# A change to a kernel

A Trainium2 kernel in Tile. Each change is traced through the code before it is run; then its result is given, and at the end why.

## The inputs

From the reference program:

~~~python
D_MODEL = 2048
BATCH = 1
SEQ = 256
DEPTH = 2
GRID_W = 64
CTX_LEN = 256
ROPE_THETA = 10000.0
NORM_EPS = 1e-6
Q_BLOCK = 128
A_HEADS = 4
A_KV_HEADS = 2
A_HEAD_DIM = 128
A_WIDTH = A_HEADS * A_HEAD_DIM
A_KV_WIDTH = A_KV_HEADS * A_HEAD_DIM
LRU_WIDTH = 512
LRU_BLOCKS = 4
LRU_CONV = 4
LRU_C = 8.0
DN_HEADS = 4
DN_HEAD_DIM = 128
DN_WIDTH = DN_HEADS * DN_HEAD_DIM
DN_CONV = 4
DN_CHUNK = 64
MLA_HEADS = 4
MLA_Q_RANK = 384
MLA_KV_RANK = 256
MLA_NOPE = 128
MLA_ROPE = 64
MLA_V = 128
MLA_WIDTH = MLA_HEADS * MLA_V
MIX_WIDTH = A_WIDTH + LRU_WIDTH + DN_WIDTH + MLA_WIDTH
IN_SPLITS = (
    A_WIDTH, A_KV_WIDTH, A_KV_WIDTH, A_WIDTH,
    LRU_WIDTH, LRU_WIDTH,
    3 * DN_WIDTH, DN_WIDTH, 4 * DN_HEADS,
    MLA_Q_RANK, MLA_KV_RANK, MLA_ROPE, MLA_WIDTH,
)
IN_WIDTH = sum(IN_SPLITS)
kernel_name = 'hybrid_parallel_heads_dit_block'
~~~

The reference program's inputs, by name, type and shape:

~~~text
x: float32 [1, 256, 2048]
c: float32 [1, 2048]
ctx: float32 [1, 256, 2048]
c_ctx: float32 [2048]
norm_w: float32 [2, 2048]
w_ada: float32 [2, 2048, 6144]
b_ada: float32 [2, 6144]
w_in: float32 [2, 2048, 5840]
w_out: float32 [2, 2048, 2048]
attn_q_norm: float32 [2, 128]
attn_k_norm: float32 [2, 128]
lru_conv_w: float32 [2, 4, 512]
lru_conv_b: float32 [2, 512]
lru_w_a: float32 [2, 2, 4, 128, 128]
lru_b_a: float32 [2, 2, 512]
lru_w_x: float32 [2, 2, 4, 128, 128]
lru_b_x: float32 [2, 2, 512]
lru_lambda: float32 [2, 2, 512]
dn_conv_w: float32 [2, 4, 1536]
dn_a_log: float32 [2, 2, 4]
dn_dt_bias: float32 [2, 2, 4]
dn_norm_w: float32 [2, 128]
mla_q_norm: float32 [2, 384]
mla_kv_norm: float32 [2, 256]
mla_w_uq: float32 [2, 384, 768]
mla_w_ukv: float32 [2, 256, 1024]
mla_q_qk_norm: float32 [2, 192]
mla_k_qk_norm: float32 [2, 192]
~~~

## The kernel

This version passes the check below. Parts that the changes do not touch are left out, as marked.

~~~python
from contextlib import ExitStack
import numpy as np
import concourse.bass as bass
import concourse.tile as tile
from concourse import mybir
from concourse._compat import with_exitstack
F32 = mybir.dt.float32
F32R = mybir.dt.float32r
BF16 = mybir.dt.bfloat16
AF = mybir.ActivationFunctionType
ALU = mybir.AluOpType
AX = mybir.AxisListType
PSUM = bass.MemoryType.PSUM
LAYERS = 2
DM = 2048
KT = 16
T = 512
TC = 256
EPS = 1e-6
TILES = (
    [f"cq{h}" for h in range(4)] + [f"ck{h}" for h in range(4)] + [f"cv{h}" for h in range(4)]
    + [f"zc{h}" for h in range(4)] + [f"zd{h}" for h in range(4)] + [f"za{h}" for h in range(4)]
# ... lines 23 to 26 left out
TIDX = {n: i for i, n in enumerate(TILES)}
# ... lines 28 to 30 left out
PRM = {}
_n = 0
for _name, _w in (("b_ada", 48), ("norm_w", 16), ("qn_a", 1), ("kn_a", 1), ("lru_cw", 16), ("lru_cb", 4),
                  ("lru_ba", 8), ("lru_bx", 8), ("lru_lam", 8), ("dn_cw", 48), ("dn_nw", 1), ("mq", 3),
                  ("mkv", 2), ("mqn", 1), ("mqr", 1), ("mkn", 1), ("mkr", 1)):
    PRM[_name] = (_n, _n + _w)
    _n += _w
NPRM = _n
CST = {}
_n = 0
for _name, _w in (("ident", 128), ("triF", 128), ("triB", 128), ("sL", 128), ("sU", 128), ("ones", 32),
                  ("permA", 128), ("permD", 128), ("halves", 32)):
    CST[_name] = (_n, _n + _w)
    _n += _w
NCST = _n
def constants():
    f = np.float32
    c = np.zeros((128, NCST), f)
    def put(name, a):
        s, e = CST[name]
        c[: a.shape[0], s:e] = a.reshape(a.shape[0], -1)
# ... lines 52 to 59 left out
    for s in (32, 64):
        same = (i // s) == (j // s)
        ms.append((same & np.where((i // s) % 2 == 0, j <= i, j >= i)).astype(f))
        mo.append(((i // (2 * s) == j // (2 * s)) & ~same).astype(f))
    put("ones", np.ones((128, 32), f))
    def partner(d, half):
        blk = d // (2 * half)
        r = d % (2 * half)
        return blk * 2 * half + (r + half) % (2 * half)
# ... lines 69 to 84 left out
    rows, cols = (t // 64).astype(f), (t % 64).astype(f)
    def tables(dim, reps):
# ... lines 87 to 97 left out
        return np.tile(cs, (reps, 1)), np.tile(sn, (reps, 1))
    rope = np.stack([np.concatenate(tables(128, 1), 1), np.concatenate(tables(64, 2), 1)])
    return c, np.concatenate(ms + mo, 1), s4, rope
class Flow:
    def __init__(self):
        self.clock, self.count = 0.0, 0
        self.tasks, self.done = [], set()
    def spawn(self, gen, delay=0.0):
        self.count += 1
        self.tasks.append([self.clock + delay, self.count, gen, None])
    def mark(self, event):
        self.done.add(event)
    def ready(self):
        for t in self.tasks:
            if t[3] is not None and t[3] in self.done:
                t[0], t[3] = self.clock, None
        return sorted((t for t in self.tasks if t[3] is None), key=lambda t: t[:2])
    def advance(self, t):
        try:
            y = next(t[2])
        except StopIteration:
            self.tasks.remove(t)
            return
        if isinstance(y, str):
            t[3] = y
        else:
            t[0] = self.clock + y
    def run(self, main):
        wait, live = None, True
        while live or self.tasks:
            q = self.ready()
            if q and q[0][0] <= self.clock:
                self.advance(q[0])
                continue
            if wait in self.done:
                wait = None
            if live and wait is None:
                try:
                    wait = next(main)
                except StopIteration:
                    live = False
                continue
            assert q, (wait, [t[3] for t in self.tasks])
            self.clock = q[0][0]
class Block:
    def __init__(self, ctx, tc, io):
        self.tc, self.nc, self.io = tc, tc.nc, io
        self.flow = Flow()
        self.last_pe = self.last_load = self.last_pool = None
        self.sb = ctx.enter_context(tc.tile_pool(name="sb", bufs=1))
        self.ps = ctx.enter_context(tc.tile_pool(name="ps", bufs=1, space=PSUM))
        self.setup()
    BUFS = {
# ... lines 151 to 153 left out
    PBUFS = {"gm": 2, "px": 6}
    def st(self, shape, tag, dtype=F32, name=None):
        return self.sb.tile(shape, dtype, tag=tag, name=name or tag, bufs=self.BUFS.get(tag, 1))
    def pt(self, shape, tag="px"):
        return self.ps.tile(shape, F32, tag=tag, name=tag, bufs=self.PBUFS[tag])
    def one(self, shape, name, dtype=F32):
        return self.sb.tile(shape, dtype, tag=name, name=name, bufs=1)
    def in_order(self, ins, us):
        self.flow.clock += us
        if self.last_pe is not None:
            self.behind(ins.ins, self.last_pe, "TensorE order")
        self.last_pe = ins.ins.name
    def mm(self, out, lhsT, rhs, start=True, stop=True, us=None):
        n = 1
        for s in rhs.shape[1:]:
            n *= s
        passes = 1 if rhs.dtype == F32R else 4
        self.in_order(self.nc.tensor.matmul(out, lhsT=lhsT, rhs=rhs, start=start, stop=stop),
                      us or max(n, 128) * passes / 2400.0)
    def tr(self, out, in_, b=0):
        n = in_.shape[0]
        self.in_order(self.nc.tensor.transpose(out, in_, self.c["ident"][b:b + n, b:b + n]), 0.107)
    def act(self, out, in_, func=AF.Identity, scale=1.0, bias=0.0, **kw):
        if func == AF.Identity and isinstance(bias, float) and bias == 0.0 and isinstance(scale, float):
            func = AF.Copy
        self.nc.scalar.activation(out=out, in_=in_, func=func, scale=scale, bias=bias, **kw)
    def tt(self, out, a, b, op, eng=None):
        i = (eng or self.nc.vector).tensor_tensor(out=out, in0=a, in1=b, op=op)
        if eng is self.nc.gpsimd:
            self.pool(i)
    def stt(self, out, in0, scalar, in1, op0, op1):
        self.nc.vector.scalar_tensor_tensor(out=out, in0=in0, scalar=scalar, in1=in1, op0=op0, op1=op1)
    def ts(self, out, in0, s1, s2, op0, op1=None, eng=None):
        if op1 is None:
            i = (eng or self.nc.vector).tensor_scalar(out=out, in0=in0, scalar1=s1, scalar2=None, op0=op0)
        else:
            i = (eng or self.nc.vector).tensor_scalar(out=out, in0=in0, scalar1=s1, scalar2=s2, op0=op0, op1=op1)
        if eng is self.nc.gpsimd:
            self.pool(i)
    def load(self, out, in_):
        i = self.nc.sync.dma_start(out=out, in_=in_).ins
        if self.last_load is not None:
            self.behind(i, self.last_load, "load order")
        self.last_load = i.name
    def behind(self, i, name, why):
        self.tc.add_manual_dep(i, name, mybir.DependencyInfo(
            mybir.DependencyClass.NoSync, mybir.DependencyReason.DATA), reason=why)
    def pool(self, ins):
        if self.last_pool is not None:
            self.behind(ins.ins, self.last_pool, "Pool order")
        self.last_pool = ins.ins.name
    def hp(self):
        return self.tc.high_priority()
    def rsqrt(self, t, n):
        self.pool(self.nc.gpsimd.tensor_tensor(out=t, in0=t, in1=self.mhalf[:, :n], op=ALU.pow))
    def setup(self):
        nc, io = self.nc, self.io
# ... lines 211 to 220 left out
        self.prm = []
# ... lines 222 to 230 left out
        self.act(th, cc, AF.Tanh, scale=0.5)
        self.stt(th, th, 1.0, cc, ALU.add, ALU.mult)
        sil = self.one([128, 32], "csil")
        self.ts(sil, th, 0.5, None, ALU.mult)
        self.csil = sil.rearrange("p (v k) -> p v k", v=2)
        self.arow = self.one([128, 128], "arow")
        nc.vector.memset(self.arow, 0.0)
        self.mod = [self.one([128, 48, 2], f"mod{l}") for l in range(LAYERS)]
        self.modA = [self.one([128, 16, 2], f"modA{l}") for l in range(LAYERS)]
        self.sp = []
    def softplus(self, x, n, w):
        a, b, z, q = (w[:, i * n:i * n + n] for i in range(4))
        self.act(a, x, AF.Abs)
        self.act(a, a, AF.Exp, scale=-1.0)
        self.ts(b, a, 2.0, None, ALU.add)
        self.nc.vector.reciprocal(out=b, in_=b)
# ... lines 247 to 249 left out
        for k in range(17, 1, -2):
            self.stt(q, q, 1.0 / k, b, ALU.add, ALU.mult)
        self.stt(q, q, 1.0, z, ALU.add, ALU.mult)
        self.ts(a, x, 0.0, None, ALU.max)
        self.stt(q, q, 2.0, a, ALU.mult, ALU.add)
        return q
    def split(self, raw, hi, lo, eng=None):
        self.act(hi, raw)
        self.tt(lo, raw, hi.bitcast(F32), ALU.subtract, eng)
    def unit_list(self):
        io, out = self.io, []
        for l in range(LAYERS):
            for u in range(4):
                out += [io["w_in"][l, TIDX[name], u] for name in self.FIRST]
            for name in self.ORDER:
                out += [io["w_in"][l, TIDX[name], u] for u in range(4)]
            out += [io["w_out"][l, f, u] for f in range(KT) for u in range(4)]
        return iter(out)
    def weights(self):
        while len(self.ahead) < 3:
            src = next(self.units, None)
            if src is None:
                break
            with self.hp():
                raw = self.st([128, 512], "raw")
                self.load(raw, src)
                hi = self.st([128, 512], "hi", F32R)
                lo = self.st([128, 512], "lo", F32R)
                self.nunit += 1
                self.split(raw, hi, lo, self.nc.gpsimd if self.nunit % self.POOL == 0 else None)
            self.ahead.append((hi, lo))
        return self.ahead.pop(0)
    def mac(self, ps, hi, lo, kk, c):
        a, b = self.hs[kk]
        w = slice((kk % 4) * 128, (kk % 4) * 128 + 128)
        self.mm(ps[:, c], hi[:, w], a[:, c], start=(kk == 0), stop=False)
        self.mm(ps[:, c], hi[:, w], b[:, c], start=False, stop=False)
        self.mm(ps[:, c], lo[:, w], a[:, c], start=False, stop=(kk == KT - 1))
    def gemm(self, t0):
        ps = self.pt([128, T], "gm")
        for u in range(4):
            hi, lo = self.weights()
            for kk in range(4 * u, 4 * u + 4):
                self.mac(ps, hi, lo, kk, slice(t0, T))
                yield
        return ps
    def gemm_multi(self, names):
        pss = [self.pt([128, T]) for g in names]
        for u in range(4):
            yield f"h{u}"
            for name, ps in zip(names, pss):
                hi, lo = self.weights()
                for kk in range(4 * u, 4 * u + 4):
                    self.mac(ps, hi, lo, kk, slice(0, T))
                    yield
            self.flow.mark(f"m{u}")
        return pss
    def ada_pe(self, l, ch):
        ps = self.pt([128, 128], "gm")
        for k in range(KT):
            with self.hp():
                raw = self.st([128, 512], "r2" if k % 2 else "c2", name="araw")
                self.load(raw, self.io["w_ada"][l, ch, k])
            for j in range(4):
                self.mm(ps[32 * j:32 * j + 2, :], self.csil[:, :, k], raw[:, 128 * j:128 * j + 128],
                        start=(k == 0), stop=(k == KT - 1), us=0.07)
            yield 0.45
        for j in range(4):
            self.act(self.arow[32 * j:32 * j + 2, :], ps[32 * j:32 * j + 2, :])
        yield 1.5
        pb = self.pt([128, 128], "gm")
        self.tr(pb, self.arow)
        self.ada_fin(l, ch * 4, pb.rearrange("p (j r) -> p j r", j=4)[:, :, 0:2])
    def ada_fin(self, l, c0, pb):
        n, w = pb.shape[1:]
        bias = self.prm[l][0]["b_ada"][:, c0:c0 + n].unsqueeze(2).to_broadcast([128, n, w])
        self.tt(self.mod[l][:, c0:c0 + n, 0:w], pb, bias, ALU.add)
    def mod_a(self, l, j):
        s = slice(4 * j, 4 * j + 4)
        nw = self.prm[l][0]["norm_w"][:, s].unsqueeze(2).to_broadcast([128, 4, 2])
        self.ts(self.modA[l][:, s, :], self.mod[l][:, 16 + 4 * j:20 + 4 * j, :], 1.0, None, ALU.add)
        self.tt(self.modA[l][:, s, :], self.modA[l][:, s, :], nw, ALU.mult)
    def ada_bg(self, items):
        for n, (l, ch, w) in enumerate(items):
            nv = 2 if l == 0 or ch < 8 else 1
            c0 = ch * 4 + 2 * w
            pe = n % 4 in self.on_pe
            acc = [] if pe else [self.st([128, 256], "aacc") for _ in range(nv)]
            for k in range(KT):
                raw = self.st([128, 256], "araw")
                i = self.nc.sync.dma_start(out=raw, in_=self.io["w_ada"][l, ch, k, :, w * 256:w * 256 + 256])
                if k == 0:
                    self.behind(i.ins, self.last_load, "load order")
                acc.append(raw)
                if pe:
                    if k % 2:
                        yield 3.0
                        if k == 1:
                            ps = self.pt([128, 128])
                        for j in range(4):
                            self.mm(ps[32 * j:32 * j + 2, :], self.csil[:, :, k - 1 + j // 2],
                                    acc[k - 1 + j // 2][:, 128 * (j % 2):128 * (j % 2) + 128],
                                    start=(k == 1), stop=(k == KT - 1), us=0.07)
                    continue
                with self.tc.high_priority(-100):
                    for v in range(nv):
                        s = self.csil[:, v, k:k + 1]
                        if k == 0:
                            self.ts(acc[v], raw, s, None, ALU.mult)
                        else:
                            self.stt(acc[v], raw, s, acc[v], ALU.mult, ALU.add)
                if k % 2:
                    yield self.pace
            if pe:
                for j in range(4):
                    self.act(self.arow[32 * j:32 * j + 2, :], ps[32 * j:32 * j + 2, :])
                yield 1.5
                pb = self.pt([128, 128])
                self.tr(pb, self.arow)
                pb = pb.rearrange("p (k i r) -> p k i r", k=2, i=2)
                self.ada_fin(l, c0, pb[:, 0, :, 0:nv])
                m = self.mod[l][:, c0:c0 + 2, 0:nv]
                self.tt(m, pb[:, 1, :, 0:nv], m, ALU.add)
            else:
                yield 4.0
                pb = yield from self.colsum([a[:, 128 * i:128 * i + 128] for a in acc[:nv] for i in range(2)])
                self.ada_fin(l, c0, pb.rearrange("p (v i) r -> p i v r", i=2)[:, 0:2, 0:nv, 0])
            self.flow.mark(f"ada{l}.{ch}.{w}")
    on_pe = ()
    def colsum(self, parts, lhsT=None, j0=0):
        p = self.pt([128, 128])
        for j, x in enumerate(parts, j0):
            k = x.shape[0]
            self.mm(p[32 * j:32 * j + 32, :], (self.c["ones"] if lhsT is None else lhsT)[0:k, :], x, us=0.07)
        return (yield from self.turn(p, j0, len(parts)))
    def turn(self, p, j0, n):
        r = slice(32 * j0, 32 * (j0 + n))
        row = self.st([128, 128], "sr", name="sr")
        self.act(row[r, :], p[r, :])
        yield 1.0
        q = self.pt([128, 128])
        self.tr(q[:, r], row[r, :], 32 * j0)
        return q.rearrange("p (j r) -> p j r", j=4)
    def ssq(self, sq, tiles=range(4), kp=slice(0, 128), lhsT=None):
        return (yield from self.colsum([sq[kp, self.tok(t)] for t in tiles], lhsT, tiles[0]))
    def rows(self, r, n):
        R = self.st([128, 4, 2 * n], "sm", F32R, name="R")
        self.nc.vector.tensor_copy(out=R[:, :, 0:n], in_=r)
        self.tt(R[:, :, n:2 * n], r, R[:, :, 0:n].bitcast(F32), ALU.subtract)
        yield 1.0
        p = self.pt([128, T])
        for t in range(4):
            self.tr(p[0:2 * n, t * 128:t * 128 + 128], R[:, t, :].bitcast(F32))
        RT = self.st([4, T], "sq", F32R, name="RT")
        self.act(RT[0:2 * n, :], p[0:2 * n, :])
        yield 1.5
        return RT
    def bc(self, RT, n, i):
        p = self.pt([128, T])
        self.mm(p, self.sel[0:2 * n, i, :], RT[0:2 * n, :])
        return p
    def sq_add(self, k, x, us=0.7):
        if k == 0:
            self.sqsum = self.pt([128, 128])
        t = self.st([128, T], "t2", name="sqx")
        self.act(t, x, AF.Square)
        yield us
        for j in range(4):
            self.mm(self.sqsum[32 * j:32 * j + 32, :], self.c["ones"], t[:, self.tok(j)], start=(k == 0),
                    stop=(k == KT - 1), us=0.07)
    def rstd(self):
        pb = yield from self.turn(self.sqsum, 0, 4)
        r = self.st([128, 4, 1], "sm", name="rx")
        self.ts(r, pb[:, :, 0:1], 1.0 / DM, EPS, ALU.mult, ALU.add)
        self.rsqrt(r.rearrange("p a b -> p (a b)"), 4)
        yield 2.0
        RT = yield from self.rows(r.to_broadcast([128, 4, 2]), 2)
        p = self.bc(RT, 2, 0)
        self.rbc = self.st([128, T], "oo", name="rbc")
        self.act(self.rbc, p)
    def make_h(self, l, k):
        hi = self.st([128, T], "h", F32R, name="hhi")
        lo = self.st([128, T], "h", F32R, name="hlo")
        u = self.xk[k]
        for half, v in ((0, 1), (1, 0)):
            c = slice(half * TC, half * TC + TC)
            a, b = self.modA[l][:, k, v:v + 1], self.mod[l][:, k, v:v + 1]
            if k % 2:
                self.ts(u[:, c], u[:, c], a, b, ALU.mult, ALU.add)
            else:
                self.act(u[:, c], u[:, c], AF.Identity, scale=a, bias=b)
        self.split(u, hi, lo)
        self.hs.append((hi, lo))
    def start0(self):
        self.xk = []
        for k in range(KT):
            with self.hp():
                x = self.st([128, T], "q2" if k < 12 else "y", name="xk")
                self.load(x, self.io["xT"][k])
            self.xk.append(x)
        self.flow.spawn(self.norm0())
        for u in range(4):
            for ch in (u, 4 + u):
                yield from self.ada_pe(0, ch)
            self.flow.spawn(self.quarter0(u))
    def norm0(self):
        for k in range(KT):
            yield from self.sq_add(k, self.xk[k])
        yield from self.rstd()
        for k in range(KT):
            self.tt(self.xk[k], self.xk[k], self.rbc, ALU.mult, self.nc.gpsimd if k % 2 else None)
        self.flow.mark("x")
    def quarter0(self, u):
        self.mod_a(0, u)
        yield "x"
        for k in range(4 * u, 4 * u + 4):
            self.make_h(0, k)
        yield 10.0
        self.flow.mark(f"h{u}")
    def start1(self):
        yield 2.0
        yield from self.rstd()
        self.xk = []
        for u in range(4):
            for k in range(4 * u, 4 * u + 4):
                x = self.st([128, T], "y", name="xk")
                self.nc.sync.dma_start(out=x, in_=self.xsrc[k])
                self.xk.append(x)
                self.tt(x, x, self.rbc, ALU.mult)
                self.make_h(1, k)
            self.flow.mark(f"h{u}")
    def conv(self, ps, w, bias, t0, tag="t2"):
        n = (T - t0) // TC
        acc = self.st([128, T], tag, name="cacc")
        self.act(acc[:, t0:], ps[:, t0:], AF.Identity, scale=w[2], bias=bias)
        a = acc[:, t0:].rearrange("p (b t) -> p b t", b=n)
        p = ps[:, t0:].rearrange("p (b t) -> p b t", b=n)
        for j, d, s in ((0, slice(2, 256), slice(0, 254)), (1, slice(1, 256), slice(0, 255)),
                        (3, slice(0, 255), slice(1, 256))):
            self.stt(a[:, :, d], p[:, :, s], w[j], a[:, :, d], ALU.mult, ALU.add)
        return acc
    def gate(self, ps):
        t0 = self.t0
        th = self.st([128, T], "t2", name="zt")
        self.act(th[:, t0:], ps[:, t0:], AF.Tanh, scale=0.5)
        return th
    def z_tile(self, g, h, ps):
        t0 = self.t0
        y = self.st([128, T], "y", name=f"y{g}{h}")
        th = self.gate(ps)
        self.stt(y[:, t0:], th[:, t0:], 1.0, ps[:, t0:], ALU.add, ALU.mult)
        self.y[g, h] = y
        self.flow.mark(f"z{g}{h}")
        return
        yield
    def zb_tile(self, n, ps):
        t0 = self.t0
        th = self.gate(ps)
        self.stt(th[:, t0:], th[:, t0:], 1.0, ps[:, t0:], ALU.add, ALU.mult)
        y = self.y["b", n]
        self.stt(y[:, t0:], th[:, t0:], 0.5, y[:, t0:], ALU.mult, ALU.mult)
        return
        yield
    def y_mul(self, g, h, o, c):
        y = self.y[g, h]
        self.stt(y[:, c], o, 0.5, y[:, c], ALU.mult, ALU.mult)
    def y_spill(self, g, h):
        i = 4 * "cda".index(g) + h
        self.nc.sync.dma_start(out=self.yd[i][:, self.t0:], in_=self.y[g, h][:, self.t0:])
    def c_gates(self, u):
        nc = self.nc
        pb = self.pt([128, 4, 128])
# ... lines 522 to 524 left out
        row = self.prm[self.l][1]
        def sm(name):
            return self.one([128, 4, 2, 4], "g_" + name)
        w = self.st([128, TC], "ct", name="gw")
# ... lines 529 to 555 left out
        G, EG, ED, EL, NB = sm("G"), sm("EG"), sm("ED"), sm("EL"), sm("NB")
# ... lines 557 to 564 left out
        DB = self.one([128, 4, 4], "g_DB")
# ... lines 566 to 569 left out
        self.act(u, ps, AF.Identity, scale=self.prm[self.l][0]["mkr"])
        sq = self.st([128, T], "sq", name="sq")
# ... lines 572 to 586 left out
        pb = yield from self.ssq(sq, kp=slice(0, 64))
# ... lines 588 to 595 left out
        acc = self.conv(ps, [cw[:, 4 * i + j:4 * i + j + 1] for j in range(4)], 0.0, t0)
# ... lines 597 to 601 left out
        sq = self.st([128, T], "sq", name="csq")
# ... lines 603 to 605 left out
    def c_keys(self, pss):
# ... lines 607 to 614 left out
        for p in range(2):
            r = rk[:, 2 * p:2 * p + 2, :]
            yield 2.5
            RT = yield from self.rows(r.rearrange("p h t -> p t h"), 2)
# ... lines 619 to 628 left out
    def cq_tile(self, h, ps):
        tl = slice(self.qt[0], 4)
        q = self.cq[h] = self.st([128, T], "q2", name=f"cq{h}")
        pb = yield from self.c_tile("q", h, ps, q)
        self.ts(self.vq[:, tl, h:h + 1], pb[:, tl, 0:1], 128 * EPS, 512 * EPS * EPS, ALU.mult, ALU.add)
        self.flow.mark(f"cq{h}")
    def cv_tile(self, h, ps):
        v = self.cv[h] = self.st([128, T], "q2", name=f"cv{h}")
        yield from self.c_tile("v", h, ps, v)
        if h == 3:
            yield 4.0
        self.flow.mark(f"cv{h}")
    def tok(self, t):
        return slice(t * 128, t * 128 + 128)
    def b4(self, m):
        return m.unsqueeze(1).to_broadcast([128, 4, 128])
    def c_lower(self):
        nc, gg = self.nc, self.gg
        C = self.st([128, 2, 4, 4, 32], "p4", name="C")
        self.E, self.LLT = [], []
        for t in range(4):
            tok = self.tok(t)
            GT = self.st([128, 2, 4, 128], "p4", name="GT")
# ... lines 652 to 654 left out
            B = self.st([128, 4, 128], "e", name="B")
# ... lines 656 to 663 left out
            E = self.st([128, 4, 128], "c2", name="E")
# ... lines 665 to 674 left out
            LLT = self.st([128, 4, 128], "r2", name="LLT")
# ... lines 676 to 687 left out
    def c_sub(self):
        nc = self.nc
        L = self.st([128, 32, 32], "p4", name="Ls")
        X = self.st([128, 32, 32], "p4", name="Xs")
        self.pool(nc.gpsimd.dma_start(out=L, in_=self.ls.rearrange("s (b r) c -> (s b) r c", b=4)))
        eng = nc.gpsimd
# ... lines 694 to 711 left out
    def c_at(self, t):
        pq = self.pt([128, 4, 128])
        pe = self.pt([128, 4, 128])
        tok = self.tok(t)
        for h in range(4):
            self.mm(pq[:, h, :], self.ck[h][:, tok], self.cq[h][:, tok])
        for h in range(4):
            self.tr(pe[:, h, :], self.E[t][:, h, :])
        A = self.E[t]
        self.act(A, pe)
        self.tt(A, A, pq, ALU.mult)
    def c_level(self, t):
        nc = self.nc
        b4 = self.b4
        FG = self.st([128, 8, 128], "p4", name="FG")
# ... lines 727 to 732 left out
        FF = self.st([128, 8, 128], "p4", name="FF")
# ... lines 734 to 738 left out
        F, FT = FF[:, 0:4, :], FF[:, 4:8, :]
        LLT = self.LLT[t]
        for lev in range(2):
# ... lines 742 to 744 left out
            Z, YT = FG[:, 0:4, :], FG[:, 4:8, :]
# ... lines 746 to 748 left out
            P = self.st([128, 4, 128], "r2", name="P")
# ... lines 750 to 761 left out
            else:
                for h in range(4):
                    self.mm(py[:, h, :], P[:, h, :], YT[:, h, :])
                X = self.st([128, 4, 128], "c2", name="XT")
                self.tt(X, FT, py, ALU.add)
        self.XT.append(X)
    def c_bk(self, t):
        gg = self.gg
        tok = self.tok(t)
        out = [self.st([128, 8, 128], "p4", name="bk") for _ in range(2)]
        for c, g, s in ((self.cv, "bh", slice(0, 4)), (self.ck, "ED", slice(4, 8))):
            p = self.pt([128, 4, 128])
            for h in range(4):
                self.tr(p[:, h, :], c[h][:, tok])
            for d in range(2):
                self.tt(out[d][:, s, :], p, gg[g][:, t, d, :].unsqueeze(2).to_broadcast([128, 4, 128]), ALU.mult)
        self.bk[t] = out
# ... lines 779 to 797 left out
    def c_lane(self, d):
        s = None
        for si, t in enumerate(((0, 1, 2, 3), (1, 0, 3, 2))[d]):
            if si == 2:
                self.flow.mark(f"half{d}")
                yield "lat"
            s = yield from self.c_step(d, t, si, s)
# ... lines 805 to 808 left out
        tok = self.tok(t)
# ... lines 810 to 867 left out
        sq = self.st([128, 128], "rt", name="osq")
# ... lines 869 to 879 left out
        self.act(o, po, AF.Identity, scale=self.prm[self.l][0]["dn_nw"])
# ... lines 881 to 888 left out
        n, S = len(chains), {}
# ... lines 890 to 903 left out
    def a_score(self, c):
        nk, rs = c["nk"], c["rs"]()
        S = self.pt([128, T])
# ... lines 907 to 912 left out
        P = self.st([128, T], "e", name="P")
        self.act(P[:, :nk], S[:, :nk], AF.Exp, scale=rs, bias=m[:, 1:2], accum_out=m[:, 2:3])
        self.nc.vector.reciprocal(out=m[:, 3:4], in_=m[:, 2:3])
        self.ts(P[:, :nk], P[:, :nk], m[:, 3:4], None, ALU.mult)
        return P
    def a_turn(self, c, P):
        nt = c["nk"] // 128
        pt = self.pt([128, 4, 128])
        for i in range(nt):
            self.tr(pt[:, i, :], P[:, i * 128:i * 128 + 128])
        PT = self.st([128, 4, 128], "r2", name="PT")
        self.act(PT[:, :nt, :], pt[:, :nt, :])
        return PT
    def a_out(self, c, PT):
        nt = c["nk"] // 128
        po = self.pt([128, 128])
        for i in range(nt):
            self.mm(po, c["v"](i), PT[:, i, :], start=(i == 0), stop=(i == nt - 1))
        g, h, t = c["to"]
        self.y_mul(g, h, po, self.tok(t))
        if t == 3:
            self.y_spill(g, h)
            self.flow.mark(f"{g}{h}")
    def rope_tab(self, i):
        t = self.st([128, 2, TC], "oo", name="rope")
        self.nc.sync.dma_start(out=t, in_=self.io["rope"][i].rearrange("p (a t) -> p a t", a=2))
        return t
    def rope(self, x, perm, tab):
        lat = x[:, TC:T]
        pp = self.pt([128, TC])
        self.mm(pp, self.c[perm], lat)
        t = self.st([128, TC], "rt")
        self.tt(t, pp, tab[:, 1, :], ALU.mult)
        self.tt(lat, lat, tab[:, 0, :], ALU.mult)
        self.tt(lat, lat, t, ALU.add)
    def ak_tile(self, g, ps):
        prm = self.prm[self.l][0]
# ... lines 950 to 957 left out
        self.act(k, ps, AF.Identity, scale=prm["kn_a"])
        sq = self.st([128, T], "sq", name="sq")
# ... lines 960 to 962 left out
        pb = yield from self.ssq(sq)
        self.ts(rk[:, :, g:g + 1], pb[:, :, 0:1], 1.0 / 128, EPS, ALU.mult, ALU.add)
        self.rope(k, "permA", self.atab)
        if g == 1:
            self.rsqrt(rk.rearrange("p t g -> p (t g)"), 8)
            yield 3.5
            RT = yield from self.rows(rk, 2)
# ... lines 970 to 974 left out
    def av_tile(self, g, ps):
        u = self.st([128, T], "sq", name="vu")
        self.act(u, ps)
        yield 1.5
        pt = self.pt([128, 4, 128])
        for t in range(4):
            self.tr(pt[:, t, :], u[:, t * 128:t * 128 + 128])
        self.act(self.aV[:, :, g, :], pt)
        self.flow.mark(f"av{g}")
# ... lines 984 to 988 left out
        sq = self.st([128, T], "sq", name="sq")
        self.act(sq[:, t0:], ps[:, t0:], AF.Square)
        yield 2.0
        pb = yield from self.ssq(sq, qt)
# ... lines 993 to 997 left out
    def a_chains(self):
        out = []
        for h in range(4):
            g = h // 2
            for t in self.qt:
                out.append(dict(
                    nk=TC if t < 2 else T, rs=lambda h=h, t=t: self.ars[:, h, t:t + 1],
                    qk=lambda h=h, g=g, t=t: [(self.aQ[h][:, self.tok(t)], self.aK[g])],
                    v=lambda i, g=g: self.aV[:, i, g, :], to=("a", h, t),
                    after=("ak", "av1", f"aq{h}", f"za{h}")))
        return out
    def dkv_tile(self, i, ps):
# ... lines 1010 to 1018 left out
        sq = self.st([128, T], "t2", name="sq")
# ... lines 1020 to 1023 left out
        pb = yield from self.ssq(self.dsk)
# ... lines 1025 to 1027 left out
        RT = yield from self.rows(sk.to_broadcast([128, 4, 2]), 2)
# ... lines 1029 to 1042 left out
        sq = self.st([128, T], "t2", name="sq")
# ... lines 1044 to 1049 left out
        pb = yield from self.ssq(self.dsq, self.qt)
        self.ts(self.dvq[:, tl], pb[:, tl, 0:1], 192 * EPS / 384, 192 * EPS * EPS, ALU.mult, ALU.add)
        self.flow.mark("dq")
    def d_group(self):
        yield "scan"
        yield "dkv"
        yield "dq"
        self.dtab = self.rope_tab(1)
        self.dp = {}
        for p in range(2):
            yield from self.d_pair(p)
            self.flow.mark(f"dp{p}")
    def d_weights(self, p):
        nc, l = self.nc, self.l
        prm = self.prm[l][0]
# ... lines 1065 to 1076 left out
    def d_pair(self, p):
        prm = self.prm[self.l][0]
# ... lines 1079 to 1082 left out
        KN = [self.st([128, T], "q2", name="KN") for _ in range(2)]
        KR = self.st([128, T], "c2", name="KR")
        V = self.st([128, 4, 2, 128], "p4", name="dV")
# ... lines 1086 to 1112 left out
        QN = [self.st([128, T], "q2", name="QN") for _ in range(2)]
        QR = self.st([128, T], "c2", name="QR")
# ... lines 1115 to 1137 left out
        RT = yield from self.rows(rk, 2)
# ... lines 1139 to 1145 left out
    def d_chains(self):
        out = []
        for h in range(4):
            p, hh = divmod(h, 2)
            r = slice(64 * hh, 64 * hh + 64)
            for t in self.qt:
                def qk(p=p, hh=hh, r=r, t=t):
                    KN, KR, QN, QR = self.dp[p][0:4]
                    return [(QN[hh][:, self.tok(t)], KN[hh]), (QR[r, self.tok(t)], KR[r, :])]
# ... lines 1155 to 1160 left out
        prm = self.prm[self.l][0]
# ... lines 1162 to 1173 left out
    def bx_tile(self, n, ps):
        nc, t0 = self.nc, self.t0
        prm = self.prm[self.l][0]
# ... lines 1177 to 1182 left out
        xs = self.conv(ps, [cw[:, 4 * n + j:4 * n + j + 1] for j in range(4)], prm["lru_cb"][:, n:n + 1], 0, "r2")
# ... lines 1184 to 1222 left out
        self.tt(y[:, t0:], hs[0][:, t0:], hs[1][:, t0:], ALU.add)
        self.y["b", n] = y
        self.flow.mark(f"b{n}")
    POOL = 1000
    FIRST = ["krab"] + [f"ck{h}" for h in range(4)] + ["ak0"]
    ORDER = (["ak1", "av0", "av1", "aq0", "za0", "aq1", "za1", "aq2", "za2", "aq3", "za3"]
             + [f"cq{h}" for h in range(4)] + [f"cv{h}" for h in range(4)] + [f"zc{h}" for h in range(4)]
             + ["dkv0", "dkv1", "dq0", "dq1", "dq2", "zd0", "zd1", "bx0", "bx1", "zd2", "zd3", "bx2", "bx3"]
             + [f"zb{h}" for h in range(4)])
    AFTER = {"cq2": "a1", "cv0": "a3", "zc0": "a1", "zc2": "a3", "dkv0": "half0", "dq0": "lat", "zd2": "scan",
             "bx0": "scan", "bx2": "d1", "zb0": "b3"}
    def layer(self, l):
        nc, flow = self.nc, self.flow
        self.l = l
        self.qt = [0, 1, 2, 3] if l < LAYERS - 1 else [2, 3]
        self.t0 = 0 if l < LAYERS - 1 else TC
        self.yd = self.tc.dram_tile([12, 128, T], F32, name=f"yd{l}")
        self.hs, self.y, self.cq, self.cv = [], {}, {}, {}
        self.vq = self.one([128, 4, 4], "vq")
        flow.done = {e for e in flow.done if e.startswith("ada")}
        flow.spawn(self.start0() if l == 0 else self.start1())
        pss = yield from self.gemm_multi(self.FIRST)
        if l == 0:
            self.pace = 2.8
            flow.spawn(self.ada_bg([(0, ch, w) for ch in range(8, 12) for w in range(2)]
                                   + [(1, 4 * a + j, w) for j in range(4) for a in range(2) for w in range(2)]))
        else:
            self.pace = 4.0
            flow.spawn(self.ada_bg([(1, ch, w) for ch in range(8, 12) for w in range(2)]))
        flow.spawn(self.krab(pss[0]))
        flow.spawn(self.ak_tile(0, pss[5]))
        flow.spawn(self.c_keys(pss[1:5]))
        flow.spawn(self.c_scan())
        flow.spawn(self.d_group())
        flow.spawn(self.attend(self.a_chains()))
        flow.spawn(self.attend(self.d_chains()))
        todo = {"ak": self.ak_tile, "av": self.av_tile, "aq": self.aq_tile, "cq": self.cq_tile, "cv": self.cv_tile,
                "dkv": self.dkv_tile, "dq": self.dq_tile, "bx": self.bx_tile, "zb": self.zb_tile}
        for name in self.ORDER:
            if name in self.AFTER and (l == 0 or name != "dkv0"):
                yield self.AFTER[name]
            g, i = name[:-1], int(name[-1])
            ps = yield from self.gemm(self.t0 if g in ("cq", "dq", "aq") or g[0] == "z" else 0)
            flow.spawn(todo[g](i, ps) if g in todo else self.z_tile(g[1], i, ps))
        yield "d3"
        self.pace = 2.0
        yield from self.out_proj(l)
    def out_proj(self, l):
        nc, t0, flow = self.nc, self.t0, self.flow
# ... lines 1272 to 1284 left out
        for f in range(KT):
# ... lines 1286 to 1296 left out
            else:
                nc.sync.dma_start(out=self.io["out"][f], in_=xo[:, TC:])
        if l == 0:
            self.xsrc = x1d
            for j in range(4):
                for a in range(2):
                    yield f"ada1.{4 * a + j}.1"
                self.mod_a(1, j)
    def stream(self):
        self.xsrc = self.io["xT"]
        self.units, self.ahead, self.nunit = self.unit_list(), [], 0
        for l in range(LAYERS):
            yield from self.layer(l)
    def run(self):
        self.flow.run(self.stream())
@with_exitstack
def block_kernel(ctx: ExitStack, tc: tile.TileContext, io):
    Block(ctx, tc, io).run()
def layout(i):
    L = LAYERS
    a = {}
    a["xT"] = np.concatenate([i["ctx"][0], i["x"][0]], 0).T.reshape(KT, 128, T)
    a["cc"] = np.concatenate([i["c"][0].reshape(KT, 128).T, i["c_ctx"].reshape(KT, 128).T], 1)
    a["w_ada"] = i["w_ada"].reshape(L, KT, 128, 12, 512).transpose(0, 3, 1, 2, 4)
    w = i["w_in"]
    cols = []
    for n in TILES:
# ... lines 1324 to 1343 left out
    def fm(x):
        return x.reshape(L, -1, 128).transpose(0, 2, 1)
    def taps(x):
        return x.reshape(L, 4, -1, 128).transpose(0, 3, 2, 1).reshape(L, 128, -1)
    one = np.ones((L, 16, 1), np.float32)
# ... lines 1349 to 1363 left out
def kernel(**inputs):
# ... lines 1365 to 1368 left out
    io = {}
    for name, a in arrays.items():
        io[name] = nc.dram_tensor(name, a.shape, mybir.dt.from_np(a.dtype), kind="ExternalInput").ap()
    io["out"] = nc.dram_tensor("out", (KT, 128, TC), F32, kind="ExternalOutput").ap()
# ... lines 1373 to 1378 left out
~~~

## The check

Each version is built for the chip and then run in the instruction-level simulator with its race detector on. The run must end, and the outputs must be finite and agree with the reference within bounds. A version can fail by a data race, a semaphore race, a deadlock, NaN or inf, wrong values, a read of memory that it has not written, or a refusal by the build. The simulator fills memory that was never written with NaN and refuses most reads of bytes that still belong to an earlier tile. Tile gives a tile its slot at its first write; tiles of one tag take their slots in the order in which the code first writes them, while other ready work may be reordered; a deadlock over slots is found when the kernel is built.

## Change 1, to the kernel above

~~~diff
--- before.py
+++ after.py
@@ -38,7 +38,7 @@
 NPRM = _n
 CST = {}
 _n = 0
-for _name, _w in (("ident", 128), ("triF", 128), ("triB", 128), ("sL", 128), ("sU", 128), ("ones", 32),
+for _name, _w in (("ident", 128), ("triF", 128), ("triB", 128), ("sL", 128), ("sU", 128), ("ones", 128),
                   ("permA", 128), ("permD", 128), ("halves", 32)):
     CST[_name] = (_n, _n + _w)
     _n += _w
@@ -61,7 +61,7 @@
         same = (i // s) == (j // s)
         ms.append((same & np.where((i // s) % 2 == 0, j <= i, j >= i)).astype(f))
         mo.append(((i // (2 * s) == j // (2 * s)) & ~same).astype(f))
-    put("ones", np.ones((128, 32), f))
+    put("ones", np.ones((128, 128), f))
     def partner(d, half):
         blk = d // (2 * half)
         r = d % (2 * half)
@@ -233,8 +233,6 @@
         sil = self.one([128, 32], "csil")
         self.ts(sil, th, 0.5, None, ALU.mult)
         self.csil = sil.rearrange("p (v k) -> p v k", v=2)
-        self.arow = self.one([128, 128], "arow")
-        nc.vector.memset(self.arow, 0.0)
         self.mod = [self.one([128, 48, 2], f"mod{l}") for l in range(LAYERS)]
         self.modA = [self.one([128, 16, 2], f"modA{l}") for l in range(LAYERS)]
         self.sp = []
@@ -253,14 +251,15 @@
         self.ts(a, x, 0.0, None, ALU.max)
         self.stt(q, q, 2.0, a, ALU.mult, ALU.add)
         return q
-    def split(self, raw, hi, lo, eng=None):
+    def split(self, raw, hi, lo):
         self.act(hi, raw)
-        self.tt(lo, raw, hi.bitcast(F32), ALU.subtract, eng)
+        self.tt(lo, raw, hi.bitcast(F32), ALU.subtract)
     def unit_list(self):
         io, out = self.io, []
         for l in range(LAYERS):
-            for u in range(4):
-                out += [io["w_in"][l, TIDX[name], u] for name in self.FIRST]
+            for g in range(0, KT, self.GROUP[l]):
+                c = slice(g % 4 * 128, (g % 4 + self.GROUP[l]) * 128)
+                out += [io["w_in"][l, TIDX[name], g // 4, :, c] for name in self.FIRST]
             for name in self.ORDER:
                 out += [io["w_in"][l, TIDX[name], u] for u in range(4)]
             out += [io["w_out"][l, f, u] for f in range(KT) for u in range(4)]
@@ -271,17 +270,18 @@
             if src is None:
                 break
             with self.hp():
-                raw = self.st([128, 512], "raw")
+                n = src.shape[1]
+                raw = self.st([128, 512], "raw")[:, 0:n]
                 self.load(raw, src)
-                hi = self.st([128, 512], "hi", F32R)
-                lo = self.st([128, 512], "lo", F32R)
-                self.nunit += 1
-                self.split(raw, hi, lo, self.nc.gpsimd if self.nunit % self.POOL == 0 else None)
+                hi = self.st([128, 512], "hi", F32R)[:, 0:n]
+                lo = self.st([128, 512], "lo", F32R)[:, 0:n]
+                self.split(raw, hi, lo)
             self.ahead.append((hi, lo))
         return self.ahead.pop(0)
     def mac(self, ps, hi, lo, kk, c):
         a, b = self.hs[kk]
-        w = slice((kk % 4) * 128, (kk % 4) * 128 + 128)
+        j = kk % (hi.shape[1] // 128)
+        w = slice(j * 128, j * 128 + 128)
         self.mm(ps[:, c], hi[:, w], a[:, c], start=(kk == 0), stop=False)
         self.mm(ps[:, c], hi[:, w], b[:, c], start=False, stop=False)
         self.mm(ps[:, c], lo[:, w], a[:, c], start=False, stop=(kk == KT - 1))
@@ -295,14 +295,14 @@
         return ps
     def gemm_multi(self, names):
         pss = [self.pt([128, T]) for g in names]
-        for u in range(4):
-            yield f"h{u}"
-            for name, ps in zip(names, pss):
+        n = self.GROUP[self.l]
+        for g in range(0, KT, n):
+            yield f"h{g + n - 1}"
+            for ps in pss:
                 hi, lo = self.weights()
-                for kk in range(4 * u, 4 * u + 4):
+                for kk in range(g, g + n):
                     self.mac(ps, hi, lo, kk, slice(0, T))
                     yield
-            self.flow.mark(f"m{u}")
         return pss
     def ada_pe(self, l, ch):
         ps = self.pt([128, 128], "gm")
@@ -319,38 +319,28 @@
         yield 1.5
         pb = self.pt([128, 128], "gm")
         self.tr(pb, self.arow)
-        self.ada_fin(l, ch * 4, pb.rearrange("p (j r) -> p j r", j=4)[:, :, 0:2])
-    def ada_fin(self, l, c0, pb):
-        n, w = pb.shape[1:]
-        bias = self.prm[l][0]["b_ada"][:, c0:c0 + n].unsqueeze(2).to_broadcast([128, n, w])
-        self.tt(self.mod[l][:, c0:c0 + n, 0:w], pb, bias, ALU.add)
-    def mod_a(self, l, j):
-        s = slice(4 * j, 4 * j + 4)
-        nw = self.prm[l][0]["norm_w"][:, s].unsqueeze(2).to_broadcast([128, 4, 2])
-        self.ts(self.modA[l][:, s, :], self.mod[l][:, 16 + 4 * j:20 + 4 * j, :], 1.0, None, ALU.add)
+        pb = pb.rearrange("p (j r) -> p j r", j=4)
+        for w in range(2):
+            self.ada_fin(l, ch, w, pb[:, 2 * w:2 * w + 2, 0:2])
+    def ada_fin(self, l, ch, w, pb):
+        c0 = 16 * w + 2 * ch if ch < 8 else 4 * ch + 2 * w
+        v = pb.shape[2]
+        bias = self.prm[l][0]["b_ada"][:, c0:c0 + 2].unsqueeze(2).to_broadcast([128, 2, v])
+        self.tt(self.mod[l][:, c0:c0 + 2, 0:v], pb, bias, ALU.add)
+    def mod_a(self, l, e):
+        s = slice(2 * e, 2 * e + 2)
+        nw = self.prm[l][0]["norm_w"][:, s].unsqueeze(2).to_broadcast([128, 2, 2])
+        self.ts(self.modA[l][:, s, :], self.mod[l][:, 16 + 2 * e:18 + 2 * e, :], 1.0, None, ALU.add)
         self.tt(self.modA[l][:, s, :], self.modA[l][:, s, :], nw, ALU.mult)
     def ada_bg(self, items):
-        for n, (l, ch, w) in enumerate(items):
+        for l, ch, w in items:
             nv = 2 if l == 0 or ch < 8 else 1
-            c0 = ch * 4 + 2 * w
-            pe = n % 4 in self.on_pe
-            acc = [] if pe else [self.st([128, 256], "aacc") for _ in range(nv)]
+            acc = [self.st([128, 256], "aacc") for _ in range(nv)]
             for k in range(KT):
                 raw = self.st([128, 256], "araw")
                 i = self.nc.sync.dma_start(out=raw, in_=self.io["w_ada"][l, ch, k, :, w * 256:w * 256 + 256])
                 if k == 0:
                     self.behind(i.ins, self.last_load, "load order")
-                acc.append(raw)
-                if pe:
-                    if k % 2:
-                        yield 3.0
-                        if k == 1:
-                            ps = self.pt([128, 128])
-                        for j in range(4):
-                            self.mm(ps[32 * j:32 * j + 2, :], self.csil[:, :, k - 1 + j // 2],
-                                    acc[k - 1 + j // 2][:, 128 * (j % 2):128 * (j % 2) + 128],
-                                    start=(k == 1), stop=(k == KT - 1), us=0.07)
-                    continue
                 with self.tc.high_priority(-100):
                     for v in range(nv):
                         s = self.csil[:, v, k:k + 1]
@@ -360,27 +350,16 @@
                             self.stt(acc[v], raw, s, acc[v], ALU.mult, ALU.add)
                 if k % 2:
                     yield self.pace
-            if pe:
-                for j in range(4):
-                    self.act(self.arow[32 * j:32 * j + 2, :], ps[32 * j:32 * j + 2, :])
-                yield 1.5
-                pb = self.pt([128, 128])
-                self.tr(pb, self.arow)
-                pb = pb.rearrange("p (k i r) -> p k i r", k=2, i=2)
-                self.ada_fin(l, c0, pb[:, 0, :, 0:nv])
-                m = self.mod[l][:, c0:c0 + 2, 0:nv]
-                self.tt(m, pb[:, 1, :, 0:nv], m, ALU.add)
-            else:
-                yield 4.0
-                pb = yield from self.colsum([a[:, 128 * i:128 * i + 128] for a in acc[:nv] for i in range(2)])
-                self.ada_fin(l, c0, pb.rearrange("p (v i) r -> p i v r", i=2)[:, 0:2, 0:nv, 0])
+            yield self.rest
+            pb = yield from self.colsum([a[:, 128 * i:128 * i + 128] for a in acc for i in range(2)])
+            self.ada_fin(l, ch, w, pb.rearrange("p (v i) r -> p i v r", i=2)[:, 0:2, 0:nv, 0])
             self.flow.mark(f"ada{l}.{ch}.{w}")
-    on_pe = ()
+    rest = 9.0
     def colsum(self, parts, lhsT=None, j0=0):
         p = self.pt([128, 128])
         for j, x in enumerate(parts, j0):
             k = x.shape[0]
-            self.mm(p[32 * j:32 * j + 32, :], (self.c["ones"] if lhsT is None else lhsT)[0:k, :], x, us=0.07)
+            self.mm(p[32 * j:32 * j + 32, :], (self.c["ones"] if lhsT is None else lhsT)[0:k, 0:32], x, us=0.07)
         return (yield from self.turn(p, j0, len(parts)))
     def turn(self, p, j0, n):
         r = slice(32 * j0, 32 * (j0 + n))
@@ -415,30 +394,31 @@
         self.act(t, x, AF.Square)
         yield us
         for j in range(4):
-            self.mm(self.sqsum[32 * j:32 * j + 32, :], self.c["ones"], t[:, self.tok(j)], start=(k == 0),
+            self.mm(self.sqsum[32 * j:32 * j + 32, :], self.c["ones"][:, 0:32], t[:, self.tok(j)], start=(k == 0),
                     stop=(k == KT - 1), us=0.07)
     def rstd(self):
-        pb = yield from self.turn(self.sqsum, 0, 4)
-        r = self.st([128, 4, 1], "sm", name="rx")
-        self.ts(r, pb[:, :, 0:1], 1.0 / DM, EPS, ALU.mult, ALU.add)
-        self.rsqrt(r.rearrange("p a b -> p (a b)"), 4)
+        v = self.st([128, 128], "sr", name="var")
+        self.ts(v, self.sqsum, 1.0 / DM, EPS, ALU.mult, ALU.add)
+        self.act(v, v, AF.Sqrt)
+        r = self.st([128, TC], "rt", name="rms")
+        self.nc.vector.reciprocal(out=r[0:96, 0:128], in_=v[0:96, :])
+        self.nc.vector.reciprocal(out=r[0:32, 128:256], in_=v[96:128, :])
         yield 2.0
-        RT = yield from self.rows(r.to_broadcast([128, 4, 2]), 2)
-        p = self.bc(RT, 2, 0)
+        p = self.pt([128, T])
+        for j in range(4):
+            b = slice(32 * (j % 3), 32 * (j % 3) + 32)
+            self.mm(p[:, self.tok(j)], self.c["ones"][b, :], r[b, 128 * (j // 3):128 * (j // 3) + 128])
         self.rbc = self.st([128, T], "oo", name="rbc")
-        self.act(self.rbc, p)
-    def make_h(self, l, k):
+        self.act(self.rbc, p, scale=1.0 / 32)
+    def make_h(self, l, k, x):
         hi = self.st([128, T], "h", F32R, name="hhi")
         lo = self.st([128, T], "h", F32R, name="hlo")
-        u = self.xk[k]
         for half, v in ((0, 1), (1, 0)):
             c = slice(half * TC, half * TC + TC)
             a, b = self.modA[l][:, k, v:v + 1], self.mod[l][:, k, v:v + 1]
-            if k % 2:
-                self.ts(u[:, c], u[:, c], a, b, ALU.mult, ALU.add)
-            else:
-                self.act(u[:, c], u[:, c], AF.Identity, scale=a, bias=b)
-        self.split(u, hi, lo)
+            self.stt(x[:, c], x[:, c], a, self.rbc[:, c], ALU.mult, ALU.mult)
+            self.act(hi[:, c], x[:, c], AF.Identity, bias=b)
+            self.stt(lo[:, c], x[:, c], b, hi[:, c].bitcast(F32), ALU.add, ALU.subtract)
         self.hs.append((hi, lo))
     def start0(self):
         self.xk = []
@@ -448,36 +428,42 @@
                 self.load(x, self.io["xT"][k])
             self.xk.append(x)
         self.flow.spawn(self.norm0())
-        for u in range(4):
-            for ch in (u, 4 + u):
-                yield from self.ada_pe(0, ch)
-            self.flow.spawn(self.quarter0(u))
+        self.arow = self.st([128, 128], "ct", name="arow")
+        self.nc.vector.memset(self.arow, 0.0)
+        yield 13.0
+        for e in range(8):
+            yield from self.ada_pe(0, e)
+            self.flow.spawn(self.eighth0(e))
     def norm0(self):
         for k in range(KT):
             yield from self.sq_add(k, self.xk[k])
         yield from self.rstd()
-        for k in range(KT):
-            self.tt(self.xk[k], self.xk[k], self.rbc, ALU.mult, self.nc.gpsimd if k % 2 else None)
         self.flow.mark("x")
-    def quarter0(self, u):
-        self.mod_a(0, u)
+    def eighth0(self, e):
+        self.mod_a(0, e)
         yield "x"
-        for k in range(4 * u, 4 * u + 4):
-            self.make_h(0, k)
-        yield 10.0
-        self.flow.mark(f"h{u}")
+        for k in range(2 * e, 2 * e + 2):
+            self.make_h(0, k, self.xk[k])
+        yield 4.0
+        self.flow.mark(f"h{2 * e + 1}")
     def start1(self):
+        xs = []
+        def load(k):
+            xs.append(self.st([128, T], "y", name="xk"))
+            self.nc.sync.dma_start(out=xs[k], in_=self.xsrc[k])
+        for k in range(6):
+            load(k)
         yield 2.0
         yield from self.rstd()
-        self.xk = []
-        for u in range(4):
-            for k in range(4 * u, 4 * u + 4):
-                x = self.st([128, T], "y", name="xk")
-                self.nc.sync.dma_start(out=x, in_=self.xsrc[k])
-                self.xk.append(x)
-                self.tt(x, x, self.rbc, ALU.mult)
-                self.make_h(1, k)
-            self.flow.mark(f"h{u}")
+        for e in range(8):
+            for w in range(2):
+                yield f"ada1.{e}.{w}"
+            self.mod_a(1, e)
+            for k in range(2 * e, 2 * e + 2):
+                if k >= 6:
+                    load(k)
+                self.make_h(1, k, xs[k])
+            self.flow.mark(f"h{2 * e + 1}")
     def conv(self, ps, w, bias, t0, tag="t2"):
         n = (T - t0) // TC
         acc = self.st([128, T], tag, name="cacc")
@@ -1223,7 +1209,7 @@
         self.tt(y[:, t0:], hs[0][:, t0:], hs[1][:, t0:], ALU.add)
         self.y["b", n] = y
         self.flow.mark(f"b{n}")
-    POOL = 1000
+    GROUP = (2, 4)
     FIRST = ["krab"] + [f"ck{h}" for h in range(4)] + ["ak0"]
     ORDER = (["ak1", "av0", "av1", "aq0", "za0", "aq1", "za1", "aq2", "za2", "aq3", "za3"]
              + [f"cq{h}" for h in range(4)] + [f"cv{h}" for h in range(4)] + [f"zc{h}" for h in range(4)]
@@ -1243,9 +1229,9 @@
         flow.spawn(self.start0() if l == 0 else self.start1())
         pss = yield from self.gemm_multi(self.FIRST)
         if l == 0:
-            self.pace = 2.8
+            self.pace = 2.3
             flow.spawn(self.ada_bg([(0, ch, w) for ch in range(8, 12) for w in range(2)]
-                                   + [(1, 4 * a + j, w) for j in range(4) for a in range(2) for w in range(2)]))
+                                   + [(1, e, w) for e in range(8) for w in range(2)]))
         else:
             self.pace = 4.0
             flow.spawn(self.ada_bg([(1, ch, w) for ch in range(8, 12) for w in range(2)]))
@@ -1298,13 +1284,9 @@
                 nc.sync.dma_start(out=self.io["out"][f], in_=xo[:, TC:])
         if l == 0:
             self.xsrc = x1d
-            for j in range(4):
-                for a in range(2):
-                    yield f"ada1.{4 * a + j}.1"
-                self.mod_a(1, j)
     def stream(self):
         self.xsrc = self.io["xT"]
-        self.units, self.ahead, self.nunit = self.unit_list(), [], 0
+        self.units, self.ahead = self.unit_list(), []
         for l in range(LAYERS):
             yield from self.layer(l)
     def run(self):
@@ -1317,7 +1299,10 @@
     a = {}
     a["xT"] = np.concatenate([i["ctx"][0], i["x"][0]], 0).T.reshape(KT, 128, T)
     a["cc"] = np.concatenate([i["c"][0].reshape(KT, 128).T, i["c_ctx"].reshape(KT, 128).T], 1)
-    a["w_ada"] = i["w_ada"].reshape(L, KT, 128, 12, 512).transpose(0, 3, 1, 2, 4)
+    wa = i["w_ada"].reshape(L, KT, 128, 3 * DM)
+    a["w_ada"] = np.concatenate([wa[..., :2 * DM].reshape(L, KT, 128, 2, 8, 256).transpose(0, 4, 1, 2, 3, 5)
+                                .reshape(L, 8, KT, 128, 512),
+                                wa[..., 2 * DM:].reshape(L, KT, 128, 4, 512).transpose(0, 3, 1, 2, 4)], 1)
     w = i["w_in"]
     cols = []
     for n in TILES:
~~~

### Trace

1. The hunks, in order.
- `CST`, `put("ones")`: `ones` grows from [128,32] to [128,128].
- `setup`: `arow` and its memset are removed.
- `split`: the `eng` argument is dropped.
- `unit_list`, `weights`, `mac`, `gemm_multi`: FIRST units become `GROUP[l]*128` wide; events become `h{g+n-1}`; marks `m{u}` go.
- `ada_pe`, `ada_fin`, `mod_a`: new column map for `mod`; `mod_a` works on pairs.
- `ada_bg`: the dead PE path goes; `rest = 9.0`.
- `colsum`, `sq_add`: `ones` sliced to `0:32`.
- `rstd`: new tiles `var` (tag sr), `rms` (tag rt), four matmuls into one px tile.
- `make_h`: the `rbc` multiply is folded in.
- `start0`, `norm0`, `eighth0`: `arow` takes tag ct; eight chunks.
- `start1`: six early loads on tag y; waits on `ada1.e.w`.
- `layer`, `out_proj`, `stream`, `layout`: item order, waits removed, `w_ada` repacked.

2. `ones`. `colsum` slices `[0:k, 0:32]`; `halves` is 32 wide, so that slice leaves it whole. `sq_add` slices `[:, 0:32]`. Other users of `ones` may sit in c_gates, c_lower and setup, which are partly left out. Growth is 96 × 4 = 384 bytes per partition, against 512 bytes freed if `arow` fits a ct slot.

3. Units. Layer 0, n=2: g=0 gives unit 0, c=0:256; g=2 gives unit 0, c=256:512; g=14 gives unit 3, c=256:512. In `mac`, `j = kk % 2`: kk=2 gives j=0, column 256 of unit 0, which is k-tile 2; kk=15 gives j=1, columns 384:512 of unit 3. Layer 1, n=4: c=0:512, j=kk%4, as before. `split` writes only `[:, 0:n]` and `mac` reads within it. Units consumed: 8×6 and 4×6, equal to those listed. No printed line waits on `m{u}`.

4. Events. Layer 0 waits h1, h3 … h15; `eighth0` marks `h{2e+1}`. Layer 1 waits h3, h7, h11, h15, all marked in `start1`. Is `self.hs` appended in k order? If several `eighth0` tasks wait on "x", `ready` sorts by (clock, count), and count follows spawn order. Each task appends both tiles without a yield, so `hs[kk]` is tile kk.

5. Layout. `wa[..., :4096]` splits as (s=2, e=8, 256) and is transposed to (L, e, KT, 128, s, 256). Chunk e holds shift columns 256e.. then scale columns 2048+256e... Shift tile 2e is `mod` column 2e; scale tile is column 16+2e. `c0 = 16*w + 2*ch` matches: ch=0 gives 0, 16; ch=7 gives 14, 30. Gates: ch=8, w=0 gives 32; ch=11, w=1 gives 46..48. `b_ada` keeps the original column order, so `c0:c0+2` is the right bias. In `ada_pe`, j=0,1 are shift and j=2,3 scale, read as `pb[:, 2w:2w+2, 0:2]`. `mod_a(l, e)` reads columns 16+2e:18+2e, written by `ada_fin` with w=1 earlier in the trace: in layer 0 before the spawn of `eighth0(e)`, in layer 1 behind `yield f"ada1.{e}.{w}"`. The reset of `flow.done` keeps events starting with "ada".

6. `arow`. The memset in `start0` covers all [128,128] before the first `self.tr(pb, self.arow)`. Its last reader is `ada_pe(0, 7)`. The other printed ct tile, `gw` in c_gates, belongs to tasks spawned after `gemm_multi` returns, that is after h15. One slot suffices for the printed users.

7. `make_h`. x becomes x·a·rbc; hi = x + b; lo = (x + b) − hi. This equals the old (x·rbc)·a + b and its split. Both tensor inputs and the pointer scalar start at partition 0. `rbc` is allocated in `rstd`, before the mark "x" and before the loop in `start1`. The y loads: BUFS is left out, so slot pressure from six early loads cannot be summed; for their slots they wait on readers of layer 0's y tiles, none of which needs `start1`.

8. `rstd`, values and operands. `sqsum` row 32j+r holds the sums of token block j, all 128 partitions written. `v` = sqrt(sum/2048 + EPS), positive. Reciprocal one writes r[0:96, 0:128]; reciprocal two writes r[0:32, 128:256] from v[96:128], one SBUF input. The matmuls:
- j=0: b=0:32, r columns 0:128, out p[:, 0:128].
- j=1: b=32:64, r columns 0:128, out p[:, 128:256].
- j=2: b=64:96, r columns 0:128, out p[:, 256:384].
- j=3: b=0:32, r columns 128:256, out p[:, 384:512].
All reads lie in written bytes; r[32:128, 128:256] and r[96:128, 0:128] stay unread. Each output is 32 equal terms, undone by `scale=1.0 / 32`. Each matmul has start and stop and its own columns; start clears bits, not data, so earlier columns survive.

9. The bank of `p`. `self.pt([128, T])` is 512 × 4 = 2048 bytes per partition, one bank. The Trainium skill, "TensorE: Matmul & The Clock Gate", states that the row tile follows the start partition of `lhsT` and `rhs`, and that matmuls in distinct row groups run concurrently, starting within about 4 ns. Here the row tiles are 0, 32, 64, 0, with K=32, and each matmul writes 128 partitions, all four quadrants of the same bank. The Trainium skill, "PSUM — Partial Sum Buffer", states that different row tiles may not access one bank at the same time, that software must synchronise them, and that such writes into one bank × quadrant raise the collision error from 4 fp32 columns up. These write 128 columns each.

10. Does anything separate them? `in_order` adds `self.behind(...)`, built with `DependencyClass.NoSync`: issue order, no semaphore. The outputs are disjoint columns, so no data dependency joins j=0 and j=1; Tile gives two TensorE instructions queue order only. The inputs of j=0, 1, 2 all come from the first reciprocal, so one wait releases all three, and the loop has no yield, so they are neighbours in the PE chain. Start and end in program order still permits overlap. The removed `bc` was a single matmul into `p`. The printed `colsum` differs: one row range, different column tiles. `turn` issues a single transpose. The pair j=0 / j=1 is an unordered same-bank write from different row tiles.

11. Forecast. Steps 2 to 7 close on printed lines, apart from slot counts and `ones` users that are left out. Those could bring a build-time deadlock or refusal, which would come first, but no printed line shows one. The fault of steps 9 and 10 stands on every schedule and is met in `norm0`'s `rstd`, at the start of layer 0, before any `make_h`. The expected first failure is a PSUM bank conflict between the first two matmuls into `p`.

Verdict before the run: it fails with a data race (chance of passing: 30 in 100).

### Result

The version failed with a data race.

~~~text
PsumBankConflict: PSUM bank conflict (core 0): PE WRITE(px_272) and the earlier PE WRITE(px_272) both use PSUM bank 5, partitions 0-31, and nothing orders them: the earlier instruction is PE instruction #89 and engine PE is only synchronized with PE instructions through #76. PSUM collision: two Tensor Engine matmuls from different row tiles (stationary operands at SBUF partitions 0 and 32, tiling mode 32x128) write the same PSUM bank quadrant (partitions 0-127 and 0-127) without ordering. The PE array runs different row tiles of one tiling mode concurrently; on trn2 this is NRT error 1004 (PSUM_COLLISION) at 4 or more fp32 columns per matmul and silently wrong sums at 1-2 columns.
Prior Instruction I-273 :  PE Matmult wait:S[DVE_49]>=7 out=[dt.float32@px_272_set:[[512, 128], [1, 128]]] in=[dt.float32@rms_251_set:[[256, 32], [1, 128]], dt.float32@cst_61_set+640:[[1056, 32], [1, 128]]] start_tensor_calc=True stop_tensor_calc=True tile_size=(32, 128) tile_position=(0, 0) 
Current Instruction I-274 :  PE Matmult out=[dt.float32@px_272_set+128:[[512, 128], [1, 128]]] in=[dt.float32@rms_251_set+8192:[[256, 32], [1, 128]], dt.float32@cst_61_set+34432:[[1056, 32], [1, 128]]] start_tensor_calc=True stop_tensor_calc=True tile_size=(32, 128) tile_position=(32, 0) 
~~~

## Trying a fix

Steps 9 and 10 found it: I-273 and I-274 are the j=0 and j=1 matmuls into `px_272`, bank 5, with `ones` and `rms` starting at partitions 0 and 32. One row tile is a repair; four reciprocals into partitions 0:32 allow one matmul.

~~~diff
--- before.py
+++ after.py
@@ -401,12 +401,10 @@
         self.ts(v, self.sqsum, 1.0 / DM, EPS, ALU.mult, ALU.add)
         self.act(v, v, AF.Sqrt)
-        r = self.st([128, TC], "rt", name="rms")
-        self.nc.vector.reciprocal(out=r[0:96, 0:128], in_=v[0:96, :])
-        self.nc.vector.reciprocal(out=r[0:32, 128:256], in_=v[96:128, :])
+        r = self.st([128, T], "sq", name="rms")
+        for j in range(4):
+            self.nc.vector.reciprocal(out=r[0:32, self.tok(j)], in_=v[32 * j:32 * j + 32, :])
         yield 2.0
         p = self.pt([128, T])
-        for j in range(4):
-            b = slice(32 * (j % 3), 32 * (j % 3) + 32)
-            self.mm(p[:, self.tok(j)], self.c["ones"][b, :], r[b, 128 * (j // 3):128 * (j // 3) + 128])
+        self.mm(p, self.c["ones"][0:32, :], r[0:32, :])
         self.rbc = self.st([128, T], "oo", name="rbc")
         self.act(self.rbc, p, scale=1.0 / 32)
~~~

One matmul of 32 rows by 512 columns writes the bank, so no second row tile can meet it. Tag `sq` already holds [128, T] tiles, and the old `rstd` held it here for `RT`, so no slot grows. What remains is hidden: in layer 1 `ada_bg` may still want a `px` slot while `gemm_multi` holds all six, which could deadlock, and the left-out users of `ones` are unseen. Both look less likely than a pass. Chance of passing: 77 in 100.

The patched version passed the check.

The run confirms that one row tile in `p` clears the conflict, and that neither a deadlock over the `sq` slot nor a left-out user of `ones` was hiding behind it; the patched version was not run on a chip. The doubt over a `px` deadlock in layer 1 was already settled before the try: a deadlock over slots is found at the build, which the failing version passed, and the patch leaves the `px` tiles as they were. The patch cures the fault. It takes four reciprocals for two and one matmul for four. One `px` tile per row tile would have been another place to mend.

## Why change 1 failed

The rule comes from the Trainium skill, "PSUM — Partial Sum Buffer": different row tiles must not access one bank at the same time, and software has to synchronise them. Disjoint columns and queue order do not do that. Before the change, `bc` wrote its `px` tile with a single matmul. At 128 columns per matmul, a chip would raise the collision error too.

The trace in hindsight. The forecast was right: steps 9 and 10 decided it, and both hold. Steps 2, 6 and 7 rested on left-out lines (other `ones` users, ct users, BUFS), and step 3 checked only printed waits on `m{u}`. The failing run got through the build, which settles the doubt over a slot deadlock or refusal there. The patched version keeps every line outside `rstd` and passes, which settles the value doubts of steps 2 to 7 in the simulator.

To carry over. When a change adds several matmuls into one PSUM tile, list the start partition of each `lhsT` and `rhs`. If they differ within one tiling mode while the outputs share a bank and quadrant, disjoint columns and TensorE issue order do not separate them.
